# A change to a kernel

A Trainium2 kernel in raw Bass. Each change is traced through the code before it is run; then its result is given, and at the end why.

## The inputs

From the reference program:

~~~python
D_MODEL = 1024
BATCH = 1
SEQ = 512
DEPTH = 1
PLE_DIM = 256
D_FF = 2816
GM_HEADS = 4
GM_HEAD_DIM = 128
GM_WIDTH = GM_HEADS * GM_HEAD_DIM
GM_CHUNK = 128
DN_HEADS = 4
DN_HEAD_DIM = 128
DN_WIDTH = DN_HEADS * DN_HEAD_DIM
DN_CHUNK = 64
N_DIR = 2
CONV_WIDTH = 5
MIX_WIDTH = GM_WIDTH + DN_WIDTH
EPS = 1e-6
SPLITS = (GM_WIDTH, 2 * GM_WIDTH, 2 * GM_WIDTH + 3 * DN_WIDTH, 2 * GM_WIDTH + 4 * DN_WIDTH,
          2 * GM_WIDTH + 4 * DN_WIDTH + N_DIR * DN_HEADS)
IN_COLS = 2 * GM_WIDTH + 4 * DN_WIDTH + 2 * N_DIR * DN_HEADS
kernel_name = 'hybrid_gmlp_gdn_macaron_encoder'
_drawn_inputs = setup_inputs
def setup_inputs(seed: int = 0) -> dict:
    key = jax.random.key(seed)
    ks = jax.random.split(key, 32)
    f32 = jnp.float32
    L = DEPTH
    def nrm(i, shape, scale):
        return jax.random.normal(ks[i], shape, f32) * scale
    def gain(i, shape):
        return 1.0 + nrm(i, shape, 0.05)
    x = nrm(0, (BATCH, SEQ, D_MODEL), 1.0)
    p = nrm(1, (DEPTH, BATCH, SEQ, PLE_DIM), 1.0)
    a_log = jnp.log(jax.random.uniform(ks[13], (L, N_DIR, DN_HEADS), f32, 1.0, 16.0))
    dt = jnp.exp(jax.random.uniform(ks[14], (L, N_DIR, DN_HEADS), f32, math.log(1e-3), math.log(1e-1)))
    dt_bias = dt + jnp.log(-jnp.expm1(-dt))
    return {
        'x': x,
        'p': p,
        'ffn1_norm': gain(2, (L, D_MODEL)),
        'ffn1_w_gate': nrm(3, (L, D_MODEL, D_FF), D_MODEL ** -0.5),
        'ffn1_w_up': nrm(4, (L, D_MODEL, D_FF), D_MODEL ** -0.5),
        'ffn1_w_down': nrm(5, (L, D_FF, D_MODEL), D_FF ** -0.5),
        'mix_norm': gain(6, (L, D_MODEL)),
        'w_in': nrm(7, (L, D_MODEL, IN_COLS), D_MODEL ** -0.5),
        'gm_ln_g': gain(8, (L, GM_HEADS, GM_HEAD_DIM)),
        'gm_ln_b': nrm(9, (L, GM_HEADS, GM_HEAD_DIM), 0.02),
        'gm_ws': nrm(10, (L, GM_HEADS, GM_CHUNK, GM_CHUNK), GM_CHUNK ** -0.5),
        'gm_bs': 1.0 + nrm(11, (L, GM_HEADS, GM_CHUNK), 0.1),
        'dn_conv_w': nrm(12, (L, CONV_WIDTH, 3 * DN_WIDTH), CONV_WIDTH ** -0.5),
        'dn_a_log': a_log,
        'dn_dt_bias': dt_bias,
        'dn_out_norm': gain(15, (L, DN_HEAD_DIM)),
        'w_out': nrm(16, (L, MIX_WIDTH, D_MODEL), MIX_WIDTH ** -0.5),
        'ffn2_norm': gain(17, (L, D_MODEL)),
        'ffn2_w_gate': nrm(18, (L, D_MODEL, D_FF), D_MODEL ** -0.5),
        'ffn2_w_up': nrm(19, (L, D_MODEL, D_FF), D_MODEL ** -0.5),
        'ffn2_w_down': nrm(20, (L, D_FF, D_MODEL), D_FF ** -0.5),
        'ple_proj': nrm(21, (L, PLE_DIM, D_MODEL), PLE_DIM ** -0.5),
        'ple_norm': gain(22, (L, D_MODEL)),
        'ple_gate_norm': gain(23, (L, D_MODEL)),
        'ple_gate_w': nrm(24, (L, D_MODEL, D_MODEL), D_MODEL ** -0.5),
        'ple_gate_b': nrm(25, (L, D_MODEL), 0.02),
        'final_norm': gain(26, (D_MODEL,)),
    }
def setup_inputs(seed=0):
    import zlib
    import numpy as np
    out = dict(_drawn_inputs(seed))
    spreads = {}
    factors = {'gm_ln_g': 3.47,
     'gm_ln_b': 8.0,
     'dn_out_norm': 3.674,
     'ffn2_norm': 3.811,
     'ple_norm': 10.168,
     'ple_gate_norm': 25.493,
     'ple_gate_b': 60.864}
    for name, (base, spread) in spreads.items():
        noise = np.random.default_rng([zlib.crc32(name.encode()), seed]).standard_normal(out[name].shape)
        drawn = base * np.exp(spread * noise) if base else spread * noise
        out[name] = __import__('jax').numpy.asarray(drawn.astype(out[name].dtype))
    for name, factor in factors.items():
        out[name] = (out[name] * factor).astype(out[name].dtype)
    return out
~~~

## The kernel

This version passes the check below. Parts that the changes do not touch are left out, as marked.

~~~python
import concourse.bass as bass
from concourse import mybir
from contextlib import ExitStack
P = 128
D = 1024
KT = D // P
T = 512
TT = T // P
FF = 2816
FP = FF // (2 * P)
HD = 4
NJ = 16
PLE = 256
EPS = 1e-6
CONV = 5
NEG = -1e30
F1 = 0
WIN = F1 + 3 * FP
WOUT = WIN + 12
F2 = WOUT + 4
PROJ = F2 + 3 * FP
GATE = PROJ + 1
NSLOT = GATE + 4
B = 32
NB = P // B
NI = 2 * TT * HD * NB
assert NI == P
def build(nc, io):
    f32, f32r, i8 = mybir.dt.float32, mybir.dt.float32r, mybir.dt.int8
    ALU, ACT = mybir.AluOpType, mybir.ActivationFunctionType
    ctx = ExitStack()
    with ctx:
        cursor = [(nc.sbuf_base + 63) // 64 * 64]
        def sb(name, shape, dt=f32, offset=None):
            n = 1 if dt == i8 else 4
            for s in shape[1:]:
                n *= s
            if offset is None:
                offset = cursor[0]
                cursor[0] += (n + 63) // 64 * 64
            return nc.alloc_sbuf_tensor_at(name, shape, dt, offset=offset)
        def sem(name):
            return ctx.enter_context(nc.semaphore(name))
        hT = sb("hT", [P, KT, T])
        x_at = cursor[0]
        xhi = sb("xhi", [P, KT, T], f32r)
        xlo = sb("xlo", [P, KT, T], f32r)
        raw = [sb(f"raw{i}", [P, 2048]) for i in range(2)]
        whi = [sb(f"whi{i}", [P, 2048], f32r) for i in range(2)]
        wlo = [sb(f"wlo{i}", [P, 2048], f32r) for i in range(2)]
        ident = sb("ident", [P, P])
        ones = sb("ones", [P, P])
        eps = sb("eps", [P, 1])
        cols = sb("cols", [P, 109])
        tri = sb("tri", [P, 2, P])
        negm = sb("negm", [P, 2, P])
        lev = sb("lev", [P, 2, 2, P], i8)
        sgn = sb("sgn", [P, 1])
        ss = sb("ss", [P, 8])
        std = sb("std", [P, 8])
        rstd = sb("rstd", [P, 8])
        pTf = sb("pTf", [P, 2, T])
        sqsum = sb("sqsum", [P, T])
        small = sb("small", [P, 15, 32])
        rrow = sqsum
        tmp_at = cursor[0]
        tmp = sb("tmp", [P, 4, T])
        arena = cursor[0]
        G_FFN1, G_MIX, G_FFN2, G_GATE, G_PLE, B_GATE, G_CONV, G_OUT = 0, 8, 16, 24, 32, 40, 48, 108
        guhi = sb("guhi", [P, 2 * FP, T], f32r)
        gulo = sb("gulo", [P, 2 * FP, T], f32r)
        end = cursor[0]
        assert end <= nc.sbuf_usable_end, (end, nc.sbuf_usable_end)
        cursor[0] = arena
        xtok = sb("xtok", [P, TT, D])
        g1rows = sb("g1rows", [8, P])
        vrows = sb("vrows", [101, P])
        sqjunk = sb("sqjunk", [P, D])
        ptok = sb("ptok", [P, TT, PLE])
        cursor[0] = arena
        qT = sb("qT", [P, HD, T])
        kT = sb("kT", [P, HD, T])
        ktok = sb("ktok", [P, TT, HD, P])
        nkv = sb("nkv", [P, TT, HD, P])
        zg_at = cursor[0]
        zg = sb("zg", [P, HD, T])
        uT_at = cursor[0]
        uT = sb("uT", [P, HD, T])
        oT_at = cursor[0]
        oT = sb("oT", [P, HD, T])
        St = sb("St", [P, 2, HD, P])
        nx_at = cursor[0]
        NTm = sb("NTm", [P, 2, HD, P])
        vn = sb("vn", [P, 2, HD, P])
        svb = sb("svb", [P, 2, T], offset=nx_at + 4096)
        d_at = cursor[0]
        Dm = sb("Dm", [P, 2, HD, P])
        Em = sb("Em", [P, 2, HD, P])
        wab = sb("wab", [P, 240], offset=d_at)
        wabhi = sb("wabhi", [P, 240], f32r, offset=d_at + 960)
        wablo = sb("wablo", [P, 240], f32r, offset=d_at + 1920)
        abT = sb("abT", [16, T], offset=d_at + 2880)
        bns = sb("bns", [P, 16, 6], offset=d_at + 4928)
        mv = sb("mv", [P, 16, 2], offset=d_at + 5312)
        lsd = sb("lsd", [P, 16], offset=d_at + 5440)
        lrs = sb("lrs", [P, 16], offset=d_at + 5504)
        t_at = cursor[0]
        Tm = sb("Tm", [P, 2, HD, P])
        wsraw = sb("wsraw", [P, HD, P], offset=t_at)
        lng = sb("lng", [P, T], offset=nx_at + 4096)
        lnb = sb("lnb", [P, T], offset=nx_at + 6144)
        wsT = sb("wsT", [P, HD, P])
        xb = sb("xb", [P, 2, TT, HD, B])
        bsb = sb("bsb", [P, T])
        kkd = sb("kkd", [P, TT, HD, B], offset=uT_at)
        gsT = sb("gsT", [32, 2, P], offset=uT_at + 2048)
        Xi = sb("Xi", [P, B, B], offset=oT_at)
        Zi = sb("Zi", [P, B, B], offset=oT_at + 4096)
        prod = sb("prod", [P, 256], offset=zg_at)
        gsi = sb("gsi", [P, 2, B], offset=zg_at + 1024)
        gi, si = gsi[:, 0, :], gsi[:, 1, :]
        Ei = sb("Ei", [P, B, B], offset=zg_at + 2048)
        assert cursor[0] <= end
        Pm = sb("Pm", [P, 2, 2, HD, P], offset=x_at)
        qd = sb("qd", [P, 2, 2, HD, P], offset=x_at + 8192)
        Rm = sb("Rm", [P, 2, 2, HD, P], offset=x_at + 16384)
        Om = sb("Om", [P, 2, 2, HD, P], offset=x_at + 24576)
        acc = sb("acc", [P, 2, T], offset=tmp_at)
        mb = sb("mb", [P, 2, T], offset=tmp_at + 4096)
        vg = sb("vg", [P, TT, T], offset=tmp_at)
        rhs = sb("rhs", [P, 2, HD, P], offset=tmp_at)
        vs = sb("vs", [P, 2, HD, P], offset=tmp_at + 4096)
        (aa, ea, gg, be, Gc, nsk, eG, neG, egl, egd, sk, s2, misc, bc8, misc2) = [small[:, i, :] for i in range(15)]
        nk = misc2[:, 0:16]
        rk2 = misc2[:, 16:32]
        cursor[0] = arena
        pThi = sb("pThi", [P, 2, T], f32r)
        pTlo = sb("pTlo", [P, 2, T], f32r)
        eT = sb("eT", [P, KT, T])
        fbc = sb("fbc", [P, D])
        otile = sb("otile", [P, TT, D])
        fjunk = sb("fjunk", [P, TT, T])
        fb = sb("fb", [P, TT])
        sgm = sb("sgm", [P, 2, T])
        assert cursor[0] <= end
        ps = ctx.enter_context(nc.psum_tensor("ps", [P, 8, T], f32))
        raw_in = [sem("raw_in0"), sem("raw_in1")]
        hi_done, lo_done, w_done = sem("hi_done"), sem("lo_done"), sem("w_done")
        x_in = [sem(f"x_in{t}") for t in range(TT)]
        vec_in, bc_in, ab_in, ws_in, p_in, f_in = [sem(s) for s in ("vec_in", "bc_in", "ab_in", "ws_in", "p_in", "f_in")]
        g1_in, g1_tr, g1_done = sem("g1_in"), sem("g1_tr"), sem("g1_done")
        const_step, const_done = sem("const_step"), sem("const_done")
        xtr_done, vtr_done, hx_act, hx_dve, cols_done, ss0_done = [
            sem(s) for s in ("xtr_done", "vtr_done", "hx_act", "hx_dve", "cols_done", "ss0_done")]
        gr_done, silu_done, ur_done, gu_done, guhi_done, gulo_done = [
            sem(s) for s in ("gr_done", "silu_done", "ur_done", "gu_done", "guhi_done", "gulo_done")]
        rr_done, y_used = sem("rr_done"), sem("y_used")
        z_scaled, ab_scaled, pair_scaled = sem("z_scaled"), sem("ab_scaled"), sem("pair_scaled")
        out_done, h_done, sq_done, acc_done = [sem(s) for s in ("out_done", "h_done", "sq_done", "acc_done")]
        stats_done, std_done, rstd_done, rb_done = [sem(s) for s in ("stats_done", "std_done", "rstd_done", "rb_done")]
        xhi_done, x_ready = sem("xhi_done"), sem("x_ready")
        conv_tap, conv_done, zact_done, zsq_done, qk_stat, tok_tr, ktok_done, nkv_done = [
            sem(s) for s in ("conv_tap", "conv_done", "zact_done", "zsq_done", "qk_stat", "tok_tr", "ktok_done", "nkv_done")]
        nk_done, rk_step = sem("nk_done"), sem("rk_step")
        wab_hi, wab_step, ab_mm, ab_tr = [sem(s) for s in ("wab_hi", "wab_step", "ab_mm", "ab_tr")]
        gate_act, gate_dve, cum_done, col_act, col_dve = [sem(s) for s in ("gate_act", "gate_dve", "cum_done", "col_act", "col_dve")]
        vgelu, ln_step, ln_sd, ln_done, ws_tr, ws_done, ugelu, sv_done, gm_step, gm_done = [
            sem(s) for s in ("vgelu", "ln_step", "ln_sd", "ln_done", "ws_tr", "ws_done", "ugelu", "sv_done", "gm_step", "gm_done")]
        zg_done = sem("zg_done")
        tap0 = sem("tap0")
        kkd_mm, kkd_done, gs_tr, gs_done, kin_in, gin_in, zi_dve, zi_exp, xi_step, xi_done = [
            sem(s) for s in ("kkd_mm", "kkd_done", "gs_tr", "gs_done", "kin_in", "gin_in", "zi_dve", "zi_exp", "xi_step", "xi_done")]
        kk_stored, inv_stored = sem("kk_stored"), sem("inv_stored")
        xb_in, r_zero, r_init = sem("xb_in"), sem("r_zero"), sem("r_init")
        grow_done, kk_done, kq_done, dpre_done, dm_done, em_done, pm_done, nt_done = [
            sem(s) for s in ("grow_done", "kk_done", "kq_done", "dpre_done", "dm_done", "em_done", "pm_done", "nt_done")]
        qd_done, o_tr, o_init = sem("qd_done"), sem("o_transposed"), sem("o_init")
        t_mm, t_copy, w_mm, x_upd, wt_mm, y_upd = [sem(s) for s in ("t_mm", "t_copy", "w_mm", "x_upd", "wt_mm", "y_upd")]
        s_zero, ks_mm, r_done, v_mm, vn_done, vs_done, o_mm, s_mm, s_upd, o_acc = [
            sem(s) for s in ("s_zero", "ks_mm", "r_done", "v_mm", "vn_done", "vs_done", "o_mm", "s_mm", "s_upd", "o_acc")]
        osq, ost, osd, oscale, orow, y_step, yhi_done, y_ready = [
            sem(s) for s in ("osq", "ost", "osd", "oscale", "orow", "y_step", "yhi_done", "y_ready")]
        p_tr, p_copy, pt_hi, pt_lo, e_mm, e_sq, e_acc = [
            sem(s) for s in ("p_tr", "p_copy", "pt_hi", "pt_lo", "e_mm", "e_sq", "e_acc")]
        e_stats, e_std, e_rstd, e_rb, en_done, gs_scaled = [sem(s) for s in ("e_stats", "e_std", "e_rstd", "e_rb", "en_done", "gs_scaled")]
        f_first, g_six, f_mul, f_bias, f_half = [sem(s) for s in ("f_first", "g_six", "f_mul", "f_bias", "f_half")]
        sg_done, ge_done, hf_done, f_tr, f_ss, f_std, f_rstd, f_out, stored = [
            sem(s) for s in ("sg_done", "ge_done", "hf_done", "f_tr", "f_ss", "f_std", "f_rstd", "f_out", "stored")]
        block = ctx.enter_context(nc.Block())
        own = lambda d, b: slice(64 * d + 16 * b, 64 * d + 16 * b + 16)
        ch = lambda jj: jj if jj >= 8 else (jj + 4) % 8
        BANK = [(o + 4) % 8 for o in range(KT)]
        def square_sum(eng, E, og, o):
            eng.wait_ge(sq_done, 8 * og + o + 1)
            if o > 1:
                eng.wait_ge(acc_done, 7 * og + o - 1)
            E.tensor_tensor(out=sqsum[:], in0=tmp[:, 0, :] if o == 1 else sqsum[:], in1=tmp[:, o % 4, :], op=ALU.add).then_inc(acc_done, 1)
        def wcol(w, n):
            return w[n % 2][:].rearrange("p (k n) -> p k n", n=256)
        def wrow(w, n, c):
            return w[n % 2][:].rearrange("p (k n) -> p k n", n=c)
        @block.sync
        def _(sp):
            def load(n, p, src, dst=None):
                if not isinstance(n, int) or n >= 2:
                    sp.wait_ge(lo_done, n - 1)
                sp.dma_start(raw[p][:].rearrange("p (k n) -> p k n", n=dst or 256), src).then_inc(raw_in[p], 16)
            def col_pair(w, i):
                return w[:, bass.ds(i * 256, 256)].rearrange("(k p) n -> p k n", p=P)
            def row_pair(w, j):
                return w[bass.ds(j * 256, 256), :].rearrange("(f p) n -> p f n", p=P)
            def ffn(n0, wg, wu, wd):
                load(n0, n0 % 2, col_pair(wg, 0))
                load(n0 + 1, (n0 + 1) % 2, col_pair(wu, 0))
                if n0 == F1:
                    rows = [("mix_norm", 0), ("ffn2_norm", 8), ("ple_gate_norm", 16), ("ple_norm", 24), ("ple_gate_b", 32)]
                    for name, r in rows:
                        sp.dma_start(vrows[r:r + 8, :], io[name][0].rearrange("(k p) -> k p", p=P)).then_inc(vec_in, 16)
                    sp.dma_start(vrows[40:100, :], io["dn_conv_w"][0].rearrange("j (t p) -> (j t) p", p=P)).then_inc(vec_in, 16)
                    sp.dma_start(vrows[100:101, :], io["dn_out_norm"]).then_inc(vec_in, 16)
                with sp.Fori(1, FP) as i:
# ... lines 222 to 263 left out
        def _(pool):
            step = [0]
            def fill(ap, v):
                nc.gpsimd.memset(ap, v).then_inc(const_step, 1)
                step[0] += 1
            def sel(ap, pattern, base, cm, op, fillv):
                pool.wait_ge(const_step, step[0])
                nc.gpsimd.affine_select(out=ap, in_=ap, pattern=pattern, compare_op=op, fill=fillv, base=base,
                                        channel_multiplier=cm).then_inc(const_step, 1)
                step[0] += 1
# ... lines 274 to 321 left out
            def zero_blocks(pr):
                for x in range(2):
                    if pr >= 2:
                        pool.wait_ge(v_mm, 2 * pr + x - 3)
                    nc.gpsimd.memset(Rm[:, pr % 2, x], 0.0).then_inc(r_zero, 1)
            zero_blocks(0)
            pool.wait_ge(ln_step, 34)
            nc.gpsimd.tensor_tensor(out=vg[:], in0=vg[:], in1=lng[:].unsqueeze(1).broadcast_to([P, TT, T]), op=ALU.mult).then_inc(ln_step, 1)
            pool.wait_ge(ln_step, 35)
            nc.gpsimd.tensor_tensor(out=vg[:], in0=vg[:], in1=lnb[:].unsqueeze(1).broadcast_to([P, TT, T]), op=ALU.add).then_inc(ln_done, 1)
            for pr in range(TT):
# ... lines 333 to 347 left out
        def _(pe):
            mm = nc.tensor.matmul
            def three(out, whi_, wlo_, hi_, lo_, start, stop):
                mm(out, whi_, hi_, start=start, stop=False)
                mm(out, whi_, lo_, start=False, stop=False)
                return mm(out, wlo_, hi_, start=False, stop=stop)
            def col_slot(n, b0, b1, xw=None, before={}):
                for k in range(KT):
                    if k in before:
                        before[k]()
                    if xw is not None:
                        pe.wait_ge(x_ready, xw + k + 1)
                    for f, b in enumerate((b0, b1)):
                        last = three(ps[:, b, :], wcol(whi, n)[:, k, f * P:(f + 1) * P], wcol(wlo, n)[:, k, f * P:(f + 1) * P],
                                     xhi[:, k, :], xlo[:, k, :], k == 0, k == KT - 1)
                last.then_inc(w_done, 1)
            def row_bcast(bank, src, n, done):
                for t in range(n):
                    last = mm(ps[:, bank, t * P:(t + 1) * P], src[:, t:t + 1].broadcast_to([P, P]), ident[:], start=True, stop=True)
                last.then_inc(done, 1)
            def norm_stats(ni, bank=BANK[0]):
                pe.wait_ge(acc_done, 7 * ni)
                for t in range(TT):
                    last = mm(ps[:, bank, t:t + 1], sqsum[:, t * P:(t + 1) * P], ones[:, 0:1], start=True, stop=True)
                last.then_inc(stats_done, 1)
            def first_slot(n, b0, b1, xw, ni):
                col_slot(n, b0, b1, xw=xw, before={6: (lambda: norm_stats(ni)) if ni else start_rest})
# ... lines 375 to 384 left out
            def norm_bcast(ni, bank=BANK[1]):
                pe.wait_ge(rstd_done, ni + 1)
                row_bcast(bank, rstd, TT, rb_done)
# ... lines 388 to 533 left out
            def spatial():
                pe.wait_ge(ln_done, 1)
                for h in (2, 3, 0, 1):
                    for c in range(TT):
                        last = mm(ps[:, 4 + h, c * P:(c + 1) * P], vg[:, c, h * P:(h + 1) * P], wsT[:, h], start=True, stop=True)
                    last.then_inc(sv_done, 1)
            def heads(bank, lhs, rhs_, done, start=True, stop=True):
                for h in range(HD):
                    last = mm(ps[:, bank, h * P:(h + 1) * P], lhs(h), rhs_(h), start=start, stop=stop)
                last.then_inc(done, 1)
            def toks(pr, x):
                c = (pr, TT - 1 - pr)[x]
                return c, slice(c * P, (c + 1) * P)
            def X(pr, x):
                return (Rm, Om)[x][:, pr % 2, x]
            def Y(pr, x):
                return (Om, Rm)[x][:, pr % 2, x]
            def grow(pr, x):
                c, tok = toks(pr, x)
                if pr:
                    pe.wait_ge(t_copy, 4 * (pr - 1) + 3 + x)
                heads(x, lambda h: Gc[:, x * 16 + c * 4 + h:x * 16 + c * 4 + h + 1].broadcast_to([P, P]), lambda h: ident[:], grow_done)
            def kk(pr, x):
                c, tok = toks(pr, x)
                if pr:
                    pe.wait_ge(y_upd, 4 * (pr - 1) + 3 + x)
                heads(2 + x, lambda h: kT[:, h, tok], lambda h: kT[:, h, tok], kk_done)
            def kq(pr, x):
                c, tok = toks(pr, x)
                pe.wait_ge(nt_done, 2 * pr + x + 1)
                heads(2 + x, lambda h: kT[:, h, tok], lambda h: qT[:, h, tok], kq_done)
            def transpose_blocks(pr, x):
                pe.wait_ge(r_init, 2 * pr + x + 1)
                pe.wait_ge(em_done, 2 * pr + x + 1)
                for h in range(HD):
                    last = nc.tensor.transpose(ps[:, x, h * P:(h + 1) * P], Rm[:, pr % 2, x, h], ident[:])
                last.then_inc(o_tr, 1)
            def t_step(pr, li, x):
                if li == 0:
                    pe.wait_ge(o_init, 2 * pr + x + 1)
                else:
                    pe.wait_ge(x_upd, 2 * pr + x + 1)
                heads(x, lambda h: NTm[:, x, h], lambda h: X(pr, x)[:, h], t_mm)
            def w_step(pr, x):
                pe.wait_ge(t_copy, 4 * pr + x + 1)
                pe.wait_ge(pm_done, 2 * pr + x + 1)
                heads(2 + x, lambda h: Y(pr, x)[:, h], lambda h: Tm[:, x, h], w_mm)
            def wt_step(pr, li, x):
                if li == 0:
                    pe.wait_ge(x_upd, 2 * pr + x + 1)
                else:
                    pe.wait_ge(t_copy, 4 * pr + 3 + x)
                    pe.wait_ge(y_upd, 4 * pr + x + 1)
                heads(2 + x, lambda h: Tm[:, x, h], lambda h: Y(pr, x)[:, h], wt_mm)
            def ks_step(pr, x):
                c, tok = toks(pr, x)
                pe.wait_ge(s_upd, 2 * pr - 1 + x) if pr else pe.wait_ge(s_zero, 1)
                heads(6 + x, lambda h: kT[:, h, tok], lambda h: St[:, x, h], ks_mm)
            def v_step(pr, x):
                pe.wait_ge(y_upd, 4 * pr + 3 + x)
                pe.wait_ge(r_done, 2 * pr + x + 1)
                heads(6 + x, lambda h: Y(pr, x)[:, h], lambda h: rhs[:, x, h], v_mm)
            def s_step(pr, x):
                c, tok = toks(pr, x)
                pe.wait_ge(vs_done, 2 * pr + x + 1)
                heads(6 + x, lambda h: ktok[:, c, h], lambda h: vs[:, x, h], s_mm)
            def o_step(pr, x):
# ... lines 601 to 608 left out
                last.then_inc(o_mm, 1)
            both = (0, 1)
            for pr in range(TT + 1):
                sc, iv = pr - 1, pr < TT
# ... lines 613 to 615 left out
                if iv:
                    for x in both:
                        grow(pr, x)
                    if pr == 0:
                        pe.wait_ge(zg_done, 2)
                    for x in both:
                        kk(pr, x)
                if pr == 1:
                    pe.wait_ge(gm_done, 2)
                if sc >= 0:
                    for x in both:
                        ks_step(sc, x)
                if iv:
                    for x in both:
                        transpose_blocks(pr, x)
                if sc >= 0:
                    for x in both:
                        v_step(sc, x)
                if iv:
                    for x in both:
                        kq(pr, x)
                    for x in both:
                        t_step(pr, 0, x)
                if 0 <= sc < TT - 1:
                    for x in both:
                        s_step(sc, x)
                if iv:
                    for x in both:
                        w_step(pr, x)
                if pr == 1:
                    pe.wait_ge(gm_done, 4)
                if sc >= 0:
                    for x in both:
                        o_step(sc, x)
                if iv:
                    for x in both:
                        wt_step(pr, 0, x)
                    for x in both:
                        t_step(pr, 1, x)
                    for x in both:
                        wt_step(pr, 1, x)
                if pr == 0:
# ... lines 658 to 698 left out
            def gate_sums():
                pe.wait_ge(e_sq, 8)
                norm_stats(3, bank=0)
            def gate_rows():
                norm_bcast(3, bank=1)
            def e_sums():
                pe.wait_ge(e_acc, 7)
                for t in range(TT):
                    last = mm(ps[:, 2, t:t + 1], pTf[:, 0, t * P:(t + 1) * P], ones[:, 0:1], start=True, stop=True)
                last.then_inc(e_stats, 1)
            def e_rows():
                pe.wait_ge(e_rstd, 1)
                row_bcast(3, rstd[:, 4:8], TT, e_rb)
# ... lines 712 to 742 left out
        def _(act):
            A = nc.scalar.activation
            def hi(n, p, cnt=None):
                act.wait_ge(raw_in[p], cnt if cnt is not None else 16 * (n // 2 + 1))
                if not isinstance(n, int) or n >= 2:
                    act.wait_ge(w_done, n - 1)
                A(whi[p][:], raw[p][:], ACT.Copy).then_inc(hi_done, 1)
            def norm_std(ni, bank=BANK[0]):
                if ni:
                    act.wait_ge(stats_done, ni)
                    A(std[:, 0:4], ps[:, bank, 0:4], ACT.Sqrt, bias=eps[:], scale=1.0 / D).then_inc(std_done, 1)
                else:
                    act.wait_ge(ss0_done, TT)
                    A(std[:, 0:4], ss[:, 0:4], ACT.Sqrt, bias=eps[:], scale=1.0 / D).then_inc(std_done, 1)
            def rows_copy(ni, bank=BANK[1]):
                act.wait_ge(rb_done, ni + 1)
                A(rrow[:], ps[:, bank, :], ACT.Copy).then_inc(rr_done, 1)
# ... lines 760 to 770 left out
                def pair(i):
                    hi(i * 2 + n0 + 2, n0 % 2, cnt=i * 16 + 16 * (n0 // 2 + 2))
                    act.wait_ge(gr_done, i + (u * FP + 1))
                    A(tmp[:, 0:2, :], tmp[:, 0:2, :], ACT.Silu).then_inc(silu_done, 1)
                    hi(i * 2 + n0 + 3, (n0 + 1) % 2, cnt=i * 16 + 16 * ((n0 + 3) // 2 + 1))
                    act.wait_ge(gu_done, i + (u * FP + 1))
                    A(guhi[:, bass.ds(i * 2, 2), :], tmp[:, 2:4, :], ACT.Copy).then_inc(guhi_done, 1)
# ... lines 778 to 786 left out
            def token_square(t):
                act.wait_ge(x_in[t], 16)
                act.wait_ge(ss0_done, t) if t else act.wait_ge(const_done, 1)
                A(sqjunk[:], xtok[:, t, :], ACT.Square, accum_out=ss[:, t:t + 1]).then_inc(ss0_done, 1)
            def x_hi(k):
                act.wait_ge(hx_act, min(k // 2 + 1, 4)) if k % 2 == 0 else act.wait_ge(hx_dve, k // 2 + 1)
                A(xhi[:, k, :], hT[:, k, :], ACT.Copy, scale=cols[:, G_FFN1 + k:G_FFN1 + k + 1]).then_inc(xhi_done, 1)
# ... lines 794 to 825 left out
            def ktok_evac(jj):
                act.wait_ge(tok_tr, jj + 1)
                A(ktok[:, :, jj, :], ps[:, 5 + jj % 2, :].rearrange("p (c d) -> p c d", c=TT), ACT.Copy).then_inc(ktok_done, 1)
            def kkd_evac(c):
                act.wait_ge(kkd_mm, c + 1)
                for b in range(NB):
                    A(kkd[b * B:(b + 1) * B, c], ps[b * B:(b + 1) * B, 5 + c % 2, :].rearrange("p (h n) -> p h n", h=HD)[:, :, b * B:(b + 1) * B],
                      ACT.Copy).then_inc(kkd_done, 1)
# ... lines 834 to 906 left out
            A(zg[:, 2:4, :], ps[:, 2:4, :], ACT.Silu).then_inc(zg_done, 1)
            act.wait_ge(ln_step, 17)
            A(lsd[:], mv[:, :, 1], ACT.Sqrt, bias=eps[:]).then_inc(ln_sd, 1)
            def ps4(b):
                return ps[:, b, :].rearrange("p (h n) -> p h n", h=HD)
            def decays(pr):
                for x in range(2):
                    it = 2 * pr + x
                    act.wait_ge(dpre_done, it + 1)
                    if pr:
                        act.wait_ge(qd_done, it - 1)
                    A(Em[:, x], ps4(x), ACT.Exp).then_inc(em_done, 1)
                    A(Dm[:, x], Dm[:, x], ACT.Exp).then_inc(dm_done, 1)
            def others(pr):
                for x in range(2):
                    act.wait_ge(o_tr, 2 * pr + x + 1)
                    A(Om[:, pr % 2, x], ps4(x), ACT.Copy).then_inc(o_init, 1)
            def t_evac(pr, li):
                for x in range(2):
                    tn = 4 * pr + 2 * li + x
                    act.wait_ge(t_mm, tn + 1)
                    if tn >= 2:
                        act.wait_ge(wt_mm, tn - 1)
                    A(Tm[:, x], ps4(x), ACT.Copy).then_inc(t_copy, 1)
# ... lines 931 to 993 left out
            def scale_first(t):
                act.wait_ge(f_rstd, t + 1)
                A(otile[:, t, 0:T], otile[:, t, 0:T], ACT.Copy, scale=rstd[:, t:t + 1]).then_inc(f_out, 1)
# ... lines 997 to 1017 left out
        def _(dve):
            V = nc.vector
            stt = nc.vector.scalar_tensor_tensor
            def lo(n, p):
                dve.wait_ge(hi_done, n + 1)
                V.tensor_tensor(out=wlo[p][:], in0=raw[p][:], in1=whi[p][:].bitcast(f32), op=ALU.subtract).then_inc(lo_done, 1)
# ... lines 1024 to 1039 left out
            def x_lo(base, k, g0):
                dve.wait_ge(xhi_done, base + k + 1)
                stt(out=xlo[:, k, :], in0=hT[:, k, :], scalar=cols[:, g0 + k:g0 + k + 1], in1=xhi[:, k, :].bitcast(f32),
                    op0=ALU.mult, op1=ALU.subtract).then_inc(x_ready, 1)
            def row_scale(ni):
                dve.wait_ge(std_done, ni + 1)
                V.reciprocal(rstd[:, 0:4], std[:, 0:4]).then_inc(rstd_done, 1)
# ... lines 1047 to 1072 left out
            def copy_x(k):
                V.tensor_copy(hT[:, k, :], ps[:, k, :]).then_inc(hx_dve, 1)
# ... lines 1075 to 1093 left out
            def z_scale(jj):
                dve.wait_ge(w_done, WIN + jj // 2 + 1)
                V.tensor_tensor(out=ps[:, jj % 4, :], in0=ps[:, jj % 4, :], in1=rrow[:], op=ALU.mult).then_inc(z_scaled, 1)
            def pair_scale(b, n, done):
                dve.wait_ge(w_done, n + 1)
                V.tensor_tensor(out=ps[:, b:b + 2, :], in0=ps[:, b:b + 2, :], in1=rrow[:].unsqueeze(1).broadcast_to([P, 2, T]),
                                op=ALU.mult).then_inc(done, 1)
# ... lines 1101 to 1106 left out
                        dve.wait_ge(conv_tap, taps[0])
                    d = j - 2
                    w = cols[:, G_CONV + j * 12 + ch(jj):G_CONV + j * 12 + ch(jj) + 1]
                    dst = a[:, max(0, -d):T - max(0, d)]
                    last = stt(out=dst, in0=z[:, max(0, d):T - max(0, -d)], scalar=w, in1=dst, op0=ALU.mult, op1=ALU.add)
                    last.then_inc(conv_done if j == 4 else conv_tap, 1)
            def nkv_evac(jj):
                dve.wait_ge(tok_tr, jj - 3)
                V.tensor_tensor(out=nkv[:, :, jj - 8, :], in0=ps[:, 5 + jj % 2, :].rearrange("p (c d) -> p c d", c=TT),
                                in1=nk[:, (jj - 8) * 4:(jj - 7) * 4].unsqueeze(2).broadcast_to([P, TT, P]), op=ALU.mult).then_inc(nkv_done, 1)
            for s in range(6):
                z_scale(2 * s)
                z_scale(2 * s + 1)
                conv(2 * s)
                lo(WIN + s + 2, (WIN + s) % 2)
                conv(2 * s + 1)
                if s == 1:
                    dve.wait_ge(ab_mm, 1)
                    V.tensor_tensor(out=abT[:], in0=ps[0:16, 7, :], in1=rrow[0:16, :], op=ALU.mult).then_inc(ab_scaled, 1)
                if s == 3:
                    abv = ps[:, 7, 0:64].rearrange("p (c j) -> p c j", j=16)
                    dve.wait_ge(gate_act, 5)
                    stt(out=aa, in0=aa, scalar=0.0, in1=ea, op0=ALU.max, op1=ALU.add).then_inc(gate_dve, 1)
                    V.tensor_scalar(s2, be, 1.0, None, ALU.add).then_inc(gate_dve, 1)
                    dve.wait_ge(gate_dve, 3)
                    V.reciprocal(be, s2).then_inc(gate_dve, 1)
                    for d in range(2):
                        last = stt(out=gg[:, 16 * d:16 * d + 16].rearrange("p (c h) -> p c h", c=TT),
                                   in0=aa.rearrange("p (c j) -> p c j", c=TT)[:, :, 4 * d:4 * d + 4], scalar=-1.0,
                                   in1=bc8[:, 16 + 4 * d:20 + 4 * d].unsqueeze(1).broadcast_to([P, TT, HD]), op0=ALU.mult, op1=ALU.mult)
                    last.then_inc(gate_dve, 1)
                    dve.wait_ge(nk_done, 1)
                    V.reciprocal(rk2, nk).then_inc(rk_step, 1)
                    dve.wait_ge(rk_step, 1)
                    V.tensor_tensor(out=rk2, in0=rk2, in1=rk2, op=ALU.mult).then_inc(rk_step, 1)
                if s == 2:
                    abv = ps[:, 7, 0:64].rearrange("p (c j) -> p c j", j=16)
                    dve.wait_ge(ab_tr, 1)
                    dve.wait_ge(bc_in, 80)
                    V.tensor_tensor(out=aa.rearrange("p (c j) -> p c j", j=8), in0=abv[:, :, 0:8],
                                    in1=bc8[:, 0:8].unsqueeze(1).broadcast_to([P, TT, 8]), op=ALU.add).then_inc(gate_dve, 1)
                if s == 4:
                    dve.wait_ge(cum_done, 1)
                    dve.wait_ge(col_act, 1)
                    V.tensor_copy(Gc, ps[:, 7, 64:96]).then_inc(col_dve, 1)
                    dve.wait_ge(col_dve, 1)
                    V.tensor_tensor(out=egd, in0=ps[:, 7, 96:128], in1=Gc, op=ALU.subtract).then_inc(col_dve, 1)
                    V.tensor_scalar(neG, eG, -1.0, None, ALU.mult).then_inc(col_dve, 1)
                    dve.wait_ge(rk_step, 2)
                    for d in range(2):
                        last = V.tensor_tensor(out=sk[:, 16 * d:16 * d + 16].rearrange("p (c h) -> p c h", c=TT),
                                               in0=be.rearrange("p (c j) -> p c j", c=TT)[:, :, 4 * d:4 * d + 4],
                                               in1=rk2.rearrange("p (h c) -> p c h", c=TT), op=ALU.mult)
                    last.then_inc(col_dve, 1)
                    dve.wait_ge(col_dve, 4)
                    V.tensor_scalar(nsk, sk, -1.0, None, ALU.mult).then_inc(col_dve, 1)
                    dve.wait_ge(col_act, 2)
                    V.tensor_tensor(out=s2, in0=sk, in1=egd, op=ALU.mult).then_inc(col_dve, 1)
                    dve.wait_ge(qk_stat, 8)
                    V.tensor_scalar(misc[:, 16:32], ps[:, 4, 16:32], EPS, float(P), ALU.add, ALU.mult).then_inc(rk_step, 1)
                if s == 5:
                    nkv_evac(8)
                    nkv_evac(9)
            lo(WIN + 8, (WIN + 8) % 2)
            pair_scale(0, WIN + 6, pair_scaled)
            nkv_evac(10)
            nkv_evac(11)
            dve.wait_ge(gin_in, 8 * 16)
            V.tensor_scalar(gi, gi, sgn[:], None, ALU.mult).then_inc(zi_dve, 1)
            dve.wait_ge(zi_dve, 1)
            row = lambda a: a.unsqueeze(2).broadcast_to([P, B, B])
            col = lambda a: a.unsqueeze(1).broadcast_to([P, B, B])
            V.tensor_tensor(out=Ei[:], in0=row(gi), in1=col(gi), op=ALU.subtract).then_inc(zi_dve, 1)
            dve.wait_ge(zi_dve, 2)
            V.tensor_scalar(Ei[:], Ei[:], 0.0, None, ALU.min).then_inc(zi_dve, 1)
            dve.wait_ge(kin_in, 8 * 16)
            V.tensor_tensor(out=Zi[0:64], in0=Zi[0:64], in1=col(si)[0:64], op=ALU.mult)
            V.tensor_tensor(out=Zi[64:P], in0=Zi[64:P], in1=row(si)[64:P], op=ALU.mult).then_inc(zi_dve, 1)
            V.memset(Xi[:], 0.0).then_inc(zi_dve, 1)
            dve.wait_ge(zi_dve, 5)
            V.memset(Xi[:].rearrange("p r c -> p (r c)")[:, 0:B * B:B + 1], 1.0).then_inc(zi_dve, 1)
            dve.wait_ge(zi_exp, 1)
            V.tensor_tensor(out=Zi[:], in0=Zi[:], in1=Ei[:], op=ALU.mult).then_inc(zi_dve, 1)
            dve.wait_ge(zi_dve, 7)
            def substitute(m0, m1):
                for m in range(m0, m1):
                    nr, ncol = B - 1 - m, m + 1
                    if m:
                        dve.wait_ge(xi_step, 2 * m)
                    w = prod[:, 0:nr * ncol].rearrange("p (r c) -> p r c", r=nr)
                    V.tensor_tensor(out=w, in0=Zi[:, m + 1:B, m:m + 1].broadcast_to([P, nr, ncol]),
                                    in1=Xi[:, m:m + 1, 0:ncol].broadcast_to([P, nr, ncol]), op=ALU.mult).then_inc(xi_step, 1)
                    dve.wait_ge(xi_step, 2 * m + 1)
                    V.tensor_tensor(out=Xi[:, m + 1:B, 0:ncol], in0=Xi[:, m + 1:B, 0:ncol], in1=w, op=ALU.add).then_inc(
                        xi_step if m < B - 2 else xi_done, 1)
            lo(WIN + 9, (WIN + 9) % 2)
            pair_scale(2, WIN + 7, pair_scaled)
            substitute(0, 10)
            lo(WIN + 10, (WIN + 10) % 2)
            substitute(10, 22)
            lo(WIN + 11, (WIN + 11) % 2)
            substitute(22, B - 1)
            pair_scale(0, WIN + 10, pair_scaled)
            dve.wait_ge(vgelu, 4)
            for t in range(TT):
                for h in range(HD):
                    V.bn_stats(bns[:, t * 4 + h, :], vg[:, t, h * P:(h + 1) * P]).then_inc(ln_step, 1)
            pair_scale(2, WIN + 11, pair_scaled)
            dve.wait_ge(ln_step, 16)
            for q in range(16):
                last = V.bn_aggr(mv[:, q, :], bns[:, q, :])
            last.then_inc(ln_step, 1)
            lo(WOUT, WOUT % 2)
            dve.wait_ge(ln_sd, 1)
            V.reciprocal(lrs[:], lsd[:]).then_inc(ln_step, 1)
            dve.wait_ge(ln_step, 18)
            for t in range(TT):
                for h in range(HD):
                    q = t * 4 + h
                    V.tensor_scalar(vg[:, t, h * P:(h + 1) * P], vg[:, t, h * P:(h + 1) * P], mv[:, q, 0:1], lrs[:, q:q + 1],
                                    ALU.subtract, ALU.mult).then_inc(ln_step, 1)
            def gmlp_out(h):
                i = (h + 2) % 4
                dve.wait_ge(sv_done, i + 1)
                if i >= 2:
                    dve.wait_ge(gm_done, i - 1)
                V.tensor_tensor(out=svb[:, h % 2, :].rearrange("p (c i) -> p c i", c=TT), in0=ps[:, 4 + h, :].rearrange("p (c i) -> p c i", c=TT),
                                in1=bsb[:, h * P:(h + 1) * P].unsqueeze(1).broadcast_to([P, TT, P]), op=ALU.add).then_inc(gm_step, 1)
                dve.wait_ge(gm_step, i + 1)
                V.tensor_tensor(out=uT[:, h, :], in0=uT[:, h, :], in1=svb[:, h % 2, :], op=ALU.mult).then_inc(gm_done, 1)
            ps4 = lambda b: ps[:, b, :].rearrange("p (h n) -> p h n", h=HD)
            both = (0, 1)
            def cell(pr, x):
                c = (pr, TT - 1 - pr)[x]
                return c, 2 * pr + x, x * 16 + c * 4
            def init_blocks(pr, x):
                c, it, q = cell(pr, x)
                dve.wait_ge(r_zero, it + 1)
                dve.wait_ge(xb_in, 16 * 2 * NB)
                for b in range(NB):
                    last = V.tensor_copy(Rm[b * B:(b + 1) * B, pr % 2, x, :, b * B:(b + 1) * B], xb[b * B:(b + 1) * B, x, c])
                last.then_inc(r_init, 1)
            def decay_args(pr, x):
                c, it, q = cell(pr, x)
                dve.wait_ge(grow_done, it + 1)
                if pr:
                    dve.wait_ge(pm_done, it - 1)
                for h in range(HD):
                    last = stt(out=Dm[:, x, h], in0=ps[:, x, h * P:(h + 1) * P], scalar=Gc[:, q + h:q + h + 1], in1=negm[:, x, :],
                               op0=ALU.subtract, op1=ALU.add)
                last.then_inc(dpre_done, 1)
            def nt(pr, x):
                c, it, q = cell(pr, x)
                dve.wait_ge(dm_done, it + 1)
                dve.wait_ge(kk_done, it + 1)
                if pr:
                    dve.wait_ge(t_mm, 4 * (pr - 1) + 3 + x)
                for h in range(HD):
                    last = stt(out=NTm[:, x, h], in0=ps[:, 2 + x, h * P:(h + 1) * P], scalar=nsk[:, q + h:q + h + 1], in1=Dm[:, x, h],
                               op0=ALU.mult, op1=ALU.mult)
                last.then_inc(nt_done, 1)
            def p_mul(pr, x):
                c, it, q = cell(pr, x)
                dve.wait_ge(kq_done, it + 1)
                if pr >= 2:
                    dve.wait_ge(o_mm, it - 3)
                V.tensor_tensor(out=Pm[:, pr % 2, x], in0=ps4(2 + x), in1=Dm[:, x], op=ALU.mult).then_inc(pm_done, 1)
            def level_mask(l, d):
                return lev[:, l, d, :].unsqueeze(1).broadcast_to([P, HD, P])
            def x_update(pr, x):
                dve.wait_ge(w_mm, 2 * pr + x + 1)
                V.copy_predicated((Rm, Om)[x][:, pr % 2, x], level_mask(0, x), ps4(2 + x)).then_inc(x_upd, 1)
            def y_update(pr, li, x):
                dve.wait_ge(wt_mm, 4 * pr + 2 * li + x + 1)
                V.copy_predicated((Om, Rm)[x][:, pr % 2, x], level_mask(li, 1 - x), ps4(2 + x)).then_inc(y_upd, 1)
            def r_step(pr, x):
                c, it, q = cell(pr, x)
                dve.wait_ge(ks_mm, it + 1)
                if pr:
                    dve.wait_ge(v_mm, it - 1)
                for h in range(HD):
                    last = stt(out=rhs[:, x, h], in0=ps[:, 6 + x, h * P:(h + 1) * P], scalar=neG[:, q + h:q + h + 1], in1=nkv[:, c, h],
                               op0=ALU.mult, op1=ALU.add)
                last.then_inc(r_done, 1)
            def vs_step(pr, x):
                c, it, q = cell(pr, x)
                dve.wait_ge(vn_done, it + 1)
                if pr:
                    dve.wait_ge(s_mm, it - 1)
                V.tensor_tensor(out=vs[:, x], in0=ps4(6 + x), in1=s2[:, q:q + 4].unsqueeze(2).broadcast_to([P, HD, P]),
                                op=ALU.mult).then_inc(vs_done, 1)
            def o_out(pr, x):
                c, it, q = cell(pr, x)
                dst = oT[:, :, c * P:(c + 1) * P]
                dve.wait_ge(o_mm, it + 1)
                if pr < 2:
                    V.tensor_copy(dst, ps4(4 + x)).then_inc(o_acc, 1)
                else:
                    dve.wait_ge(o_acc, 2 * (TT - 1 - pr) + 2)
                    V.tensor_tensor(out=dst, in0=ps4(4 + x), in1=dst, op=ALU.add).then_inc(o_acc, 1)
            def s_update(pr, x):
                c, it, q = cell(pr, x)
                dve.wait_ge(s_mm, it + 1)
                for h in range(HD):
                    last = stt(out=St[:, x, h], in0=St[:, x, h], scalar=egl[:, q + h:q + h + 1], in1=ps[:, 6 + x, h * P:(h + 1) * P],
                               op0=ALU.mult, op1=ALU.add)
                last.then_inc(s_upd, 1)
            def y_lo(h):
                dve.wait_ge(yhi_done, h + 1)
                V.tensor_tensor(out=xlo[:, h, :], in0=uT[:, h, :], in1=xhi[:, h, :].bitcast(f32), op=ALU.subtract).then_inc(y_ready, 1)
            for pr in range(TT + 1):
                sc, iv = pr - 1, pr < TT
                if iv:
                    for x in both:
                        decay_args(pr, x)
                if sc >= 0:
                    for x in both:
                        r_step(sc, x)
                if iv:
                    for x in both:
                        nt(pr, x)
                    for x in both:
                        init_blocks(pr, x)
                if sc >= 0:
                    for x in both:
                        vs_step(sc, x)
                if iv:
                    for x in both:
                        p_mul(pr, x)
                if iv:
                    for x in both:
                        x_update(pr, x)
                if sc == TT - 1:
                    y_lo(0)
                    y_lo(1)
                if sc >= 0:
                    for x in both:
                        o_out(sc, x)
                        if sc < TT - 1:
                            s_update(sc, x)
                if iv:
                    for x in both:
                        y_update(pr, 0, x)
                    for x in both:
                        y_update(pr, 1, x)
                    if pr == 0:
                        lo(WOUT + 1, (WOUT + 1) % 2)
                        for h in (2, 3, 0, 1):
                            gmlp_out(h)
            y_lo(2)
            y_lo(3)
            for h in range(HD):
                dve.wait_ge(osq, h + 1)
                V.tensor_tensor(out=oT[:, h, :], in0=oT[:, h, :], in1=zg[:, h, :], op=ALU.mult).then_inc(y_step, 1)
            dve.wait_ge(ost, 1)
            V.tensor_scalar(misc[:, 16:32], misc[:, 16:32], EPS, None, ALU.mult).then_inc(rk_step, 1)
            dve.wait_ge(rk_step, 4)
            stt(out=misc[:, 0:16], in0=ps[:, 0, 0:16], scalar=1.0 / P, in1=misc[:, 16:32], op0=ALU.mult, op1=ALU.add).then_inc(osd, 1)
            dve.wait_ge(osd, 2)
            V.reciprocal(misc[:, 0:16], misc[:, 0:16]).then_inc(oscale, 1)
            for h in range(HD):
                dve.wait_ge(orow, h + 1)
                dve.wait_ge(y_step, HD + h)
                stt(out=oT[:, h, :], in0=oT[:, h, :], scalar=cols[:, G_OUT:G_OUT + 1], in1=ps[:, h, :], op0=ALU.mult, op1=ALU.mult).then_inc(y_step, 1)
                if h:
                    dve.wait_ge(yhi_done, 4 + h)
                    V.tensor_tensor(out=xlo[:, 3 + h, :], in0=oT[:, h - 1, :], in1=xhi[:, 3 + h, :].bitcast(f32), op=ALU.subtract).then_inc(y_ready, 1)
            dve.wait_ge(yhi_done, 8)
            V.tensor_tensor(out=xlo[:, 7, :], in0=oT[:, 3, :], in1=xhi[:, 7, :].bitcast(f32), op=ALU.subtract).then_inc(y_ready, 1)
            lo(WOUT + 2, WOUT % 2)
            residual(1, None, 1.0, G_FFN2)
            lo(F2 + 1, (F2 + 1) % 2)
            ffn(1, F2)
            dve.wait_ge(pt_hi, 1)
            V.tensor_tensor(out=pTlo[:], in0=pTf[:], in1=pThi[:].bitcast(f32), op=ALU.subtract).then_inc(pt_lo, 1)
            residual(2, PROJ - 1, 0.5, G_GATE)
            lo(GATE, GATE % 2)
            esum = pTf[:, 0, :]
            for o in range(1, KT):
                dve.wait_ge(e_sq, o + 1)
                if o == 1:
                    V.tensor_tensor(out=esum, in0=tmp[:, 0, :], in1=tmp[:, 1, :], op=ALU.add).then_inc(e_acc, 1)
                else:
                    dve.wait_ge(e_acc, o - 1)
                    V.tensor_tensor(out=esum, in0=esum, in1=tmp[:, o % 4, :], op=ALU.add).then_inc(e_acc, 1)
            lo(GATE + 1, (GATE + 1) % 2)
            row_scale(3)
            dve.wait_ge(e_std, 1)
            V.reciprocal(rstd[:, 4:8], std[:, 4:8]).then_inc(e_rstd, 1)
            dve.wait_ge(rr_done, 4)
            def gate_scale(o):
                dve.wait_ge(g_six, 1) if o == 6 else dve.wait_ge(w_done, GATE + o // 2 + 1)
                if o >= 2:
                    dve.wait_ge(ge_done, o - 1)
                V.tensor_tensor(out=sgm[:, o % 2, :], in0=ps[:, BANK[o], :], in1=rrow[:], op=ALU.mult).then_inc(gs_scaled, 1)
            gate_scale(0)
            gate_scale(1)
            lo(GATE + 2, GATE % 2)
            dve.wait_ge(e_rb, 1)
            dve.wait_ge(e_sq, 8)
            for o in range(KT):
                stt(out=eT[:, o, :], in0=eT[:, o, :], scalar=cols[:, G_PLE + o:G_PLE + o + 1], in1=ps[:, 3, :], op0=ALU.mult, op1=ALU.mult).then_inc(en_done, 1)
            for o in range(KT):
                dve.wait_ge(sg_done, o + 1)
                dve.wait_ge(en_done, 8)
                V.tensor_tensor(out=eT[:, o, :], in0=eT[:, o, :], in1=sgm[:, o % 2, :], op=ALU.mult).then_inc(ge_done, 1)
                dve.wait_ge(ge_done, o + 1)
                V.tensor_tensor(out=hT[:, o, :], in0=hT[:, o, :], in1=eT[:, o, :], op=ALU.add).then_inc(hf_done, 1)
                if o in (1, 3):
                    gate_scale(o + 1)
                    gate_scale(o + 2)
                if o == 1:
                    lo(GATE + 3, (GATE + 1) % 2)
                if o == 5:
                    gate_scale(6)
                    dve.wait_ge(f_in, 16)
                    dve.wait_ge(f_first, 1)
                    for t in range(TT):
                        V.tensor_tensor(out=otile[:, t, 0:T], in0=ps[:, 4 + t, :], in1=fbc[:, 0:T], op=ALU.mult).then_inc(f_mul, 1)
                if o == 6:
                    dve.wait_ge(f_ss, TT)
                    V.tensor_scalar(fb[:], ss[:, 0:4], 1.0 / D, EPS, ALU.mult, ALU.add).then_inc(f_bias, 1)
                    gate_scale(7)
            for t in range(TT):
                dve.wait_ge(f_std, t + 1)
                V.reciprocal(rstd[:, t:t + 1], std[:, t:t + 1]).then_inc(f_rstd, 1)
                dve.wait_ge(f_rstd, t + 1)
                stt(out=otile[:, t, T:D], in0=ps[:, t, :], scalar=rstd[:, t:t + 1], in1=fbc[:, T:D], op0=ALU.mult, op1=ALU.mult).then_inc(f_half, 1)
_INS = ["x", "p", "ffn1_norm", "ffn1_w_gate", "ffn1_w_up", "ffn1_w_down", "mix_norm", "w_in", "gm_ln_g", "gm_ln_b", "gm_ws",
        "gm_bs", "dn_conv_w", "dn_a_log", "dn_dt_bias", "dn_out_norm", "w_out", "ffn2_norm", "ffn2_w_gate", "ffn2_w_up",
        "ffn2_w_down", "ple_proj", "ple_norm", "ple_gate_norm", "ple_gate_w", "ple_gate_b", "final_norm"]
def kernel(**inputs):
    import numpy as np
    import concourse.bacc as bacc
    from concourse.bass_utils import run_bass_kernel_spmd as run
    nc = bacc.Bacc("TRN2", target_bir_lowering=False, num_devices=1)
    arrays, io = {}, {}
    for name in _INS:
        a = np.ascontiguousarray(inputs[name])
        arrays[f"in_{name}"] = a
        io[name] = nc.dram_tensor(f"in_{name}", a.shape, mybir.dt.from_np(a.dtype), kind="ExternalInput").ap()
    io["out"] = nc.dram_tensor("out_0", (1, T, D), mybir.dt.float32, kind="ExternalOutput").ap()
    io["kk_rows"] = nc.dram_tensor("kk_rows", (P, TT * HD, B), mybir.dt.float32, kind="Internal").ap()
    io["inv_rows"] = nc.dram_tensor("inv_rows", (P, B, B), mybir.dt.float32, kind="Internal").ap()
    build(nc, io)
    r = run(nc, [arrays], core_ids=[0])
    return r.results[0]["out_0"]
~~~

## The check

Each version is built for the chip and then run in the instruction-level simulator with its race detector on. The run must end, and the outputs must be finite and agree with the reference within bounds. A version can fail by a data race, a semaphore race, a deadlock, NaN or inf, wrong values, a read of memory that it has not written, or a refusal by the build. The simulator fills memory that was never written with NaN and refuses most reads of bytes that still belong to an earlier tile.

## Change 1, to the kernel above

~~~diff
--- before.py
+++ after.py
@@ -1219,10 +1219,10 @@
             lo(WOUT, WOUT % 2)
             dve.wait_ge(ln_sd, 1)
             V.reciprocal(lrs[:], lsd[:]).then_inc(ln_step, 1)
-            dve.wait_ge(ln_step, 18)
-            for t in range(TT):
-                for h in range(HD):
-                    q = t * 4 + h
+            def center(q0, q1):
+                dve.wait_ge(ln_step, 18)
+                for q in range(q0, q1):
+                    t, h = divmod(q, HD)
                     V.tensor_scalar(vg[:, t, h * P:(h + 1) * P], vg[:, t, h * P:(h + 1) * P], mv[:, q, 0:1], lrs[:, q:q + 1],
                                     ALU.subtract, ALU.mult).then_inc(ln_step, 1)
             def gmlp_out(h):
@@ -1323,16 +1323,21 @@
                     for x in both:
                         r_step(sc, x)
                 if iv:
+                    if pr == 0:
+                        for x in both:
+                            init_blocks(0, x)
                     for x in both:
                         nt(pr, x)
-                    for x in both:
-                        init_blocks(pr, x)
+                    if pr == 0:
+                        center(0, 8)
                 if sc >= 0:
                     for x in both:
                         vs_step(sc, x)
                 if iv:
                     for x in both:
                         p_mul(pr, x)
+                    if pr == 0:
+                        center(8, 16)
                 if iv:
                     for x in both:
                         x_update(pr, x)
@@ -1347,6 +1352,9 @@
                 if iv:
                     for x in both:
                         y_update(pr, 0, x)
+                    if pr < TT - 1:
+                        for x in both:
+                            init_blocks(pr + 1, x)
                     for x in both:
                         y_update(pr, 1, x)
                     if pr == 0:
~~~

### Trace

**Step 1. Hunks, in order.**
- Hunk 1 turns the sixteen centring instructions into `center(q0, q1)`. It reads `mv`, `lrs` and `vg`, writes `vg`, and waits and increments `ln_step`.
- Hunk 2 moves `init_blocks(0, x)` ahead of `nt(0, x)` and drops the call for later `pr` at that place. It puts `center(0, 8)` after `nt(0, ·)` and `center(8, 16)` after `p_mul(0, ·)`. Buffers: `Rm`, `xb`, `vg`, `mv`, `lrs`; semaphores: `r_init`, `r_zero`, `xb_in`, `ln_step`.
- Hunk 3 calls `init_blocks(pr + 1, x)` between `y_update(pr, 0, ·)` and `y_update(pr, 1, ·)` for pr = 0, 1, 2.

**Step 2. Hunk 1: indices and counts.**
`divmod(q, HD)` gives t = q // 4 and h = q % 4, the same pairs as before. `ln_step` gets 16 from `bn_stats`, 1 from the last `bn_aggr` and 1 from the reciprocal, so 18. `center(0, 8)` brings it to 26 and `center(8, 16)` to 34. The second call's wait for 18 is already met. Pool's `pool.wait_ge(ln_step, 34)` can be met only by all sixteen, as before.

**Step 3. Hunk 1: who owns the bytes of `mv` and `lrs` at the new read time?**
The tensors are placed by `mv = sb("mv", [P, 16, 2], offset=d_at + 5312)` and `lrs = sb("lrs", [P, 16], offset=d_at + 5504)`. So `mv` covers d_at+5312 to d_at+5440, and `lrs` covers d_at+5504 to d_at+5568.

`Dm` starts at d_at and has 2·4·128·4 = 4096 bytes. `Em` follows at d_at+4096 and ends at d_at+8192. `Em[:, 0]` is d_at+4096 to d_at+6144. Both `mv` and `lrs` lie wholly inside `Em[:, 0]`.
- `mv` is at byte 1216 of `Em[:, 0]`, elements 304 to 335, thus h = 2, columns 48 to 79.
- `lrs` is at byte 1408, elements 352 to 367, thus h = 2, columns 96 to 111.

Before the change, all centring stood on the Vector queue ahead of `decay_args(0, 0)`, whose `dpre_done` releases the overwriting of `Em`. That position was what kept the statistics alive.

**Step 4. Trip pr = 0 by hand.**
On Vector the order is now: reciprocal into `lrs`; `decay_args(0, 0)` and `(0, 1)`, giving `dpre_done` = 1 and 2; `init_blocks(0, ·)`; `nt(0, 0)`; `nt(0, 1)`; `center(0, 8)`; `p_mul(0, ·)`; `center(8, 16)`.

On ScalarE, `decays(0)` runs `act.wait_ge(dpre_done, it + 1)`, then `A(Em[:, x], ps4(x), ACT.Exp).then_inc(em_done, 1)`, then `A(Dm[:, x], Dm[:, x], ACT.Exp).then_inc(dm_done, 1)`. With x = 0 the first of these replaces all of `Em[:, 0]`, including `mv` and `lrs`.

`nt(0, 0)` runs `dve.wait_ge(dm_done, it + 1)`, that is 1. The `Dm` exponential comes after the `Em` exponential on the ScalarE queue, which the Trainium skill's PSUM page gives as strict FIFO. So by the time `center(0, 8)` starts, the `Em[:, 0]` write has taken place. No schedule lets a centring instruction see the real statistics.

**Step 5. Is this a race or an ordered overwrite?**
The chain is: `Em[:, 0]` write, `Dm[:, 0]` write, `dm_done` = 1, wait in `nt(0, 0)`, centring read. The next write of `Em[:, 0]` is in `decays(1)`, behind `act.wait_ge(qd_done, it - 1)`. The `Em` reuse also stands behind `dpre_done` 3, whose instruction follows both centring calls on Vector. On the other side, the reciprocal's write of `lrs` precedes `dpre_done` = 1 on the same Vector queue. Every access pair is therefore ordered, and the damage is to values.

**Step 6. What values come out?**
`ps4(0)` holds `Gc` broadcast by `grow`. `gg` is built from a nonnegative softplus sum times -1.0 and a `bc8` factor, whose preparation is left out. As a cumulative log decay it should be nonpositive, so its exponential lies in 0 to 1: finite, though possibly tiny. The centring therefore computes (vg − decay) · decay in place of (vg − mean) · 1/std. Moreover each partition normally has its own mean and scale, while `Em` here is a row repeated over partitions. Pool then multiplies by `lng`, `spatial` multiplies by `wsT`, and `gmlp_out` folds the result into `uT`, half of the mixer's output. With `gm_ln_g` scaled by 3.47, this is far outside rounding.

**Step 7. Hunk 2: moved `init_blocks(0, ·)`.**
It waits `r_zero` 1 and 2. Pool's `zero_blocks(0)` precedes its `ln_step` wait, so no cycle closes there. `transpose_blocks(0, x)` may now run ahead of `nt(0, x)`. Does `t_step` then read `NTm` too early? `kq(0, ·)` stands earlier on the PE queue with `pe.wait_ge(nt_done, 2 * pr + x + 1)`, which holds `t_step` back. The transposes write bank x and wait `em_done`, after Vector's and ScalarE's reads of that bank.

**Step 8. Hunk 3: `init_blocks(pr + 1, ·)`.**
For pr = 0 it needs `r_zero` 3 and 4. Pool reaches its loop after `ln_step` 34, already issued by Vector before this point. The loop body at Pool is partly left out; its visible inputs, such as `em_done`, do not come from later Vector work.

For pr = 1, `zero_blocks(2)` waits `v_mm` 1 and 2, from `v_step(0, ·)` early in PE trip 1. For pr = 2, `zero_blocks(3)` waits 3 and 4, from `v_step(1, ·)` in PE trip 2. Slot `Rm[:, (pr + 1) % 2]` was last read by `v_step(pr - 1, ·)`, exactly the awaited count. `r_init` rises in the order 1 to 8, each rise matching `transpose_blocks`.

**Step 9. Aliases of `vg`, `lng` and `lnb`.**
`rhs` and `vs` reuse `vg` from pr = 1 on, behind `gmlp_out`'s `sv_done` waits. `svb` reuses `lng` and `lnb` behind the same waits, which follow `ln_done`. `NTm` occupies nx_at to nx_at+4096, below `lng`. These close.

**Step 10. Weighing.**
One fault stands and is met on every schedule: all sixteen centring instructions read `mv` and `lrs` after `decays(0)` has filled those bytes with decay factors. The accesses are ordered and the bytes are written and finite, so the forecast is finite but wrong outputs. A race report on the `Em` overlap is the lesser possibility, should the detector not carry ScalarE queue order through `dm_done`.

Verdict before the run: it gives wrong values (chance of passing: 3 in 100).

### Result

The version read memory that it had not written, or went out of bounds.

~~~text
RuntimeError: Attempt to read data for sbuf tensor mv_98 (id: 55) accessed memory that's potentially conflicting with
  - Em_92 (line 41, 
~~~

## Trying a fix

Steps 3 and 4 found this: `mv_98` (id 55) is the read tensor, `Em_92` (line 41, cut there) the conflicting one. A repair must keep `mv` and `lrs` live through `center(8, 16)`; the arena is full, but dead `Zi` bytes serve without undoing the deferral.

~~~diff
--- before.py
+++ after.py
@@ -102,7 +102,7 @@
         abT = sb("abT", [16, T], offset=d_at + 2880)
         bns = sb("bns", [P, 16, 6], offset=d_at + 4928)
-        mv = sb("mv", [P, 16, 2], offset=d_at + 5312)
+        mv = sb("mv", [P, 16, 2], offset=oT_at + 4096)
         lsd = sb("lsd", [P, 16], offset=d_at + 5440)
-        lrs = sb("lrs", [P, 16], offset=d_at + 5504)
+        lrs = sb("lrs", [P, 16], offset=oT_at + 4224)
         t_at = cursor[0]
         Tm = sb("Tm", [P, 2, HD, P])
~~~

The last `Zi` read is waited for before `bn_aggr` writes `mv`. The first `oT` write is `o_out(0, 0)` in trip 1, after `gmlp_out` has waited on `sv_done`, which follows every centring. No count or space total changes. The remaining risks are a left-out user of `oT` or `Zi`, and a Pool wait that makes the earlier `init_blocks` deadlock; both look small. Chance of passing: 84 in 100.

The patched version passed the check.

The run confirms that no printed check objects once `mv` and `lrs` lie in the former `Zi` bytes; it does not show behaviour on a chip, where the patched version was not run. The patch cures the fault and gives up nothing of the change. `lsd` and `bns` stay inside `Em[:, 0]`, which is safe: their last printed reads precede `decay_args`. The hunks were not tested one by one, so none is proven alone.

## Why change 1 failed

The deciding rule comes from the check's text: most reads through one tensor of bytes that now belong to another are refused, before any value is compared. Before the change, all centring preceded `decay_args`, whose `dpre_done` releases the write. By the code's order a chip would centre with decay factors and give wrong values (not run).

The trace in hindsight. Steps 3 to 5 reached the real overlap and order; their byte numbers recount correctly. The forecast of the check's result went wrong in step 10. Step 5 ends "the damage is to values", which holds for a chip by the code's order, and step 10's "the bytes are written and finite" may hold there too. Neither decides the check: step 10 went from them to "finite but wrong outputs" as if the simulator would carry out an ordered read under another tensor's name. The check says that it "refuses most reads of bytes that still belong to an earlier tile". Here `mv` and `Em` are separate tensors made by separate `sb` calls, so that sentence, set beside step 4, gives the refusal at the first centring read. Step 10 weighed only a race report as the alternative.

Step 8 is also loose. It says `Rm` was last read by `v_step`, but `Y` is `(Om, Rm)[x]`, so for x = 0 `v_step` reads `Om`. There PE last reads `Rm` as `X` in `t_step(pr - 1, 1, 0)`, earlier on its queue, so the `v_mm` wait still covers it. Step 8 also names `em_done` among the visible inputs of the Pool loop body; the page prints none of that body, so that sentence had no support. The patched version keeps both `init_blocks` moves and ran to its end, so they raise no deadlock there.

To carry over. When reads are moved later past a handshake such as `dpre_done`, compare the byte range of each operand with every tensor that shares those bytes, and find whether one of them is written before the moved read. Either of the two may be the one placed by `offset=`: here it was `mv`, while `Em` came from the cursor. In this check, most ordered reads of bytes another tensor has since written are refused as memory reads, before wrong values can be judged.
